# A change to a kernel

A Trainium2 kernel in raw Bass. Each change is traced through the code before it is run; then its result is given, and at the end why.

## The inputs

From the reference program:

~~~python
D_MODEL = 2048
BATCH = 1
SEQ = 512
DEPTH = 1
DEC_BATCH = 1
DEC_SEQ = 256
PAST_LEN = 128
ATTN_HEADS = 16
ATTN_HEAD_DIM = 128
ATTN_WIDTH = ATTN_HEADS * ATTN_HEAD_DIM
DILATED_PATTERNS = ((128, 1), (512, 4), (2048, 16))
N_BUCKETS = 32
BUCKET_MAX_DIST = 1024
SSM_HEADS = 32
SSM_HEAD_DIM = 64
SSM_WIDTH = SSM_HEADS * SSM_HEAD_DIM
SSM_GROUPS = 4
SSM_HEADS_PER_GROUP = SSM_HEADS // SSM_GROUPS
SSM_STATE = 128
CONV_WIDTH = 5
CHUNK = 128
CONV_CH = SSM_WIDTH + 2 * SSM_GROUPS * SSM_STATE
MIX_WIDTH = ATTN_WIDTH + SSM_WIDTH
IN_COLS = 4 * ATTN_WIDTH + SSM_WIDTH + CONV_CH + 2 * SSM_HEADS
EPS = 1e-6
kernel_name = "hybrid_dilated_attn_ssd_encoder"
_drawn_inputs = setup_inputs
def setup_inputs(seed: int = 0) -> dict:
    key = jax.random.key(seed)
    ks = jax.random.split(key, 16)
    f32 = jnp.float32
    dt0 = jnp.exp(jax.random.uniform(ks[8], (DEPTH, SSM_HEADS), f32) * (math.log(0.1) - math.log(0.001))
                  + math.log(0.001))
    dt1 = jnp.exp(jax.random.uniform(ks[9], (DEPTH, SSM_HEADS), f32) * (math.log(0.1) - math.log(0.001))
                  + math.log(0.001))
    return {
        "x_prompt": jax.random.normal(ks[0], (BATCH, SEQ, D_MODEL), f32),
        "x_sample": jax.random.normal(ks[1], (DEC_BATCH, DEC_SEQ, D_MODEL), f32),
        "pre_norm_g": 1.0 + 0.1 * jax.random.normal(ks[2], (DEPTH, D_MODEL), f32),
        "w_in": jax.random.normal(ks[3], (DEPTH, D_MODEL, IN_COLS), f32) * D_MODEL ** -0.5,
        "rel_bias_table": 0.5 * jax.random.normal(ks[4], (N_BUCKETS, ATTN_HEADS), f32),
        "attn_norm_g": 1.0 + 0.1 * jax.random.normal(ks[5], (DEPTH, ATTN_WIDTH), f32),
        "conv_w": jax.random.normal(ks[6], (DEPTH, CONV_WIDTH, CONV_CH), f32) * CONV_WIDTH ** -0.5,
        "conv_b": 0.02 * jax.random.normal(ks[7], (DEPTH, CONV_CH), f32),
        "dt_bias_fwd": dt0 + jnp.log(-jnp.expm1(-dt0)),
        "dt_bias_bwd": dt1 + jnp.log(-jnp.expm1(-dt1)),
        "a_log_fwd": jnp.log(jax.random.uniform(ks[10], (DEPTH, SSM_HEADS), f32, 1.0, 16.0)),
        "a_log_bwd": jnp.log(jax.random.uniform(ks[11], (DEPTH, SSM_HEADS), f32, 1.0, 16.0)),
        "d_skip": 1.0 + 0.1 * jax.random.normal(ks[12], (DEPTH, SSM_HEADS), f32),
        "ssm_norm_g": 1.0 + 0.1 * jax.random.normal(ks[13], (DEPTH, SSM_WIDTH), f32),
        "w_out": jax.random.normal(ks[14], (DEPTH, MIX_WIDTH, D_MODEL), f32) * MIX_WIDTH ** -0.5,
        "post_norm_g": 1.0 + 0.1 * jax.random.normal(ks[15], (DEPTH, D_MODEL), f32),
    }
def setup_inputs(seed=0):
    import zlib
    import numpy as np
    out = dict(_drawn_inputs(seed))
    spreads = {}
    factors = {'conv_b': 2.956}
    for name, (base, spread) in spreads.items():
        noise = np.random.default_rng([zlib.crc32(name.encode()), seed]).standard_normal(out[name].shape)
        drawn = base * np.exp(spread * noise) if base else spread * noise
        out[name] = __import__('jax').numpy.asarray(drawn.astype(out[name].dtype))
    for name, factor in factors.items():
        out[name] = (out[name] * factor).astype(out[name].dtype)
    return out
~~~

## The kernel

This version passes the check below. Parts that the changes do not touch are left out, as marked.

~~~python
import math
from contextlib import ExitStack
import numpy as np
import concourse.bass as bass
from concourse import mybir
P = 128
D_MODEL = 2048
SEQ, DEC_SEQ = 512, 256
T = SEQ + DEC_SEQ
HEADS, HEAD_DIM = 16, 128
WINDOWS = ((128, 1), (512, 4), (2048, 16))
N_BUCKETS, BUCKET_MAX_DIST = 32, 1024
SSM_HEADS, SSM_GROUPS = 32, 4
Q_SCALE = HEAD_DIM ** -0.5
# ... lines 15 to 18 left out
KT = D_MODEL // P
TT = T // P
PCH = SEQ // P
HALF_T = T // 2
KC = 4
NCH = KT // KC
SSM_TILES = 16
COL_Q, COL_K, COL_V, COL_ZA, COL_ZS, COL_XS, COL_B, COL_C, COL_DT = (
    0, 2048, 4096, 6144, 8192, 10240, 12288, 12800, 13312)
LOOP_COLS = (COL_Q, COL_K)
END_COLS = (COL_ZA + 15 * 128, COL_ZS + 15 * 128)
Q, K = range(2)
TILES = len(LOOP_COLS)
# ... lines 32 to 47 stand in the diff
}
CONV_TILES = PRO_TILES + WIN
NC = CONV_TILES * NCH
HK = KT // 2
HP = 14
HTOT = NP * HP
# ... lines 54 to 96 left out
def encoder(nc, x_prompt, x_sample, pre_g, w_in, rel_table, attn_g, conv_w, conv_b, dtb_f, dtb_b,
# ... lines 98 to 103 left out
    with ctx:
# ... lines 105 to 111 left out
        def sem(name):
            return ctx.enter_context(nc.semaphore(name))
        h_hi = sb("h_hi", [P, KT * T], f32r)
        h_lo_at = place[0]
        h_lo = sb("h_lo", [P, KT * T], f32r)
        h_lo_f = nc.alloc_sbuf_tensor_at("h_lo_f", [P, KT * T], f32, offset=h_lo_at)
# ... lines 118 to 121 left out
        q_hi, q_lo, k_hi, k_lo = (sb(n, [P, T], f32r) for n in ("q_hi", "q_lo", "k_hi", "k_lo"))
        raw_qk = nc.alloc_sbuf_tensor_at("raw_qk", [P, 4 * T], f32, offset=qk_at)
# ... lines 124 to 235 left out
        x_squared, x_ms, x_root, x_rinv, x_scaled = (sem(n) for n in (
            "x_squared", "x_ms", "x_root", "x_rinv", "x_scaled"))
        cols_ready, cols_read, brow_ready, brow_read = (sem(n) for n in (
            "cols_ready", "cols_read", "brow_ready", "brow_read"))
        table_ones = sem("table_ones")
        w_zeroed = sem("w_zeroed")
        xt_done, h_hi_done, h_lo_done = sem("xt_done"), sem("h_hi_done"), sem("h_lo_done")
        w_in_s = [sem(f"w_in{c}") for c in range(NCH)]
        w_hi_done, w_lo_done, w_used = sem("w_hi_done"), sem("w_lo_done"), sem("w_used")
        raw_in = [sem(f"raw_in_{n}") for n in "abcd"]
        wsum_done, half_done, snap_done, comb_done, c21_done = (sem(n) for n in (
            "wsum_done", "half_done", "snap_done", "comb_done", "c21_done"))
        c1_out, c2_out, win_out = sem("c1_out"), sem("c2_out"), [sem(f"win_out{i}") for i in range(2)]
        y12_out, y12_in, y12_back = sem("y12_out"), sem("y12_in"), sem("y12_back")
        t_sum, t_hi_done, t_lo_done = sem("t_sum"), sem("t_hi_done"), sem("t_lo_done")
# ... lines 251 to 256 stand in the diff
        dt_log, dt_out, dtt_ready, dt_exp_arg, dt_exp, a_exp, adt_ready = (sem(n) for n in (
            "dt_log", "dt_out", "dtt_ready", "dt_exp_arg", "dt_exp", "a_exp", "adt_ready"))
        cum_ready, loc_read, rows_read, coef_exp, coef_done = (sem(n) for n in (
            "cum_ready", "loc_read", "rows_read", "coef_exp", "coef_done"))
        rows_stored = sem("rows_stored")
        strip_in, decay_in, er_in, cb_in = sem("strip_in"), sem("decay_in"), sem("er_in"), sem("cb_in")
        scores_ready, sscores_ready, pt_ready, pts_ready, pv_ready, vt_ready = (sem(n) for n in (
            "scores_ready", "sscores_ready", "pt_ready", "pts_ready", "pv_ready", "vt_ready"))
        biased, negmax, probs_exp, normed, pt_out, pt_lo_done, pts_out, pts_lo_done, v_lo_done = (sem(n) for n in (
            "biased", "negmax", "probs_exp", "normed", "pt_out", "pt_lo_done", "pts_out", "pts_lo_done", "v_lo_done"))
        o_out, o_sq, att_gated, ua_stored, vt_out = (sem(n) for n in (
            "o_out", "o_sq", "att_gated", "ua_stored", "vt_out"))
        conved, xs_silu, xt_ready, xt_out, xsc_done, decay_arg, decay_exp, wmat_done = (sem(n) for n in (
            "conved", "xs_silu", "xt_ready", "xt_out", "xsc_done", "decay_arg", "decay_exp", "wmat_done"))
        off_ready, off_read, diag_ready, diag_read, y_gated, ys_stored = (sem(n) for n in (
            "off_ready", "off_read", "diag_ready", "diag_read", "y_gated", "ys_stored"))
        dve_seq = sem("dve_seq")
        u_first_in, w2_piece_hi, w2_piece_lo = sem("u_first_in"), sem("w2_piece_hi"), sem("w2_piece_lo")
        u_in, w2_in = sem("u_in"), [sem(f"w2_in{i}") for i in range(2)]
        g_in = sem("g_in")
        usq_added = sem("usq_added")
        usq_done, m_hi_done, m_lo_done, w2_hi_done, w2_lo_done = (sem(n) for n in (
            "usq_done", "m_hi_done", "m_lo_done", "w2_hi_done", "w2_lo_done"))
        ssum_ready, stat_ready, stat_read, r_root, r_ready, part_ready, acc_added = (sem(n) for n in (
            "ssum_ready", "stat_ready", "stat_read", "r_root", "r_ready", "part_ready", "acc_added"))
        xb_in = [sem(f"xb_in{i}") for i in range(XB)]
        fin_sq, fin_ms, fin_root, fin_done, y_out = (sem(n) for n in (
            "fin_sq", "fin_ms", "fin_root", "fin_done", "y_out"))
        w_rows = w_in[0].rearrange("(k p) n -> p k n", p=P)
# ... lines 286 to 298 stand in the diff
        def _(sp):
# ... lines 300 to 321 left out
            def load_w(n, col, c, rows=None):
                k0 = (c if rows is None else rows) * KC
                src = w_rows[:, k0:k0 + KC, ds(col, P)]
                sp.wait_ge(w_lo_done, n - NCH + 1)
                sp.dma_start(w_raw[:, c, :].rearrange("p (k n) -> p k n", k=KC), src).then_inc(w_in_s[c], 16)
# ... lines 327 to 352 left out
            def load_raw(q, p, kind, after=None, count=None):
                kh, n = divmod(q, 2)
                dst = (raw_a, raw_b, raw_c, raw_d)[q]
                pitch, cols, _ = PAIR_KINDS[kind]
                src = w_rows[:, kh * HK:(kh + 1) * HK, ds(p * pitch + cols[n], P)]
                if after is not None:
                    sp.wait_ge(after, count)
                sp.dma_start(dst.rearrange("p (k n) -> p k n", k=HK), src).then_inc(raw_in[q], 16)
            def store_c1(p, kind):
                pitch, _, rows = PAIR_KINDS[kind]
                dst = zx_scr[ds(p * pitch + rows[0], P), :]
                sp.wait_ge(comb_done, 3 * p + 3)
                sp.dma_start(dst, c1_buf).then_inc(c1_out, 16)
            def store_c2(p, kind):
                pitch, _, rows = PAIR_KINDS[kind]
                dst = zx_scr[ds(p * pitch + rows[1], P), :]
                sp.wait_ge(c21_done, p + 1)
                sp.dma_start(dst, c2_buf).then_inc(c2_out, 16)
            def pair_transfers(p, before, this, after):
                if before is not None:
                    store_c2(p - 1, before)
                load_raw(0, p + 1, after, wsum_done, 4 * p + 4)
                load_raw(1, p + 1, after, w_lo_done, half_of(p, 10))
# ... lines 376 to 390 stand in the diff
            with sp.Fori(XS_P + 1, Z_P - 1) as p:
                pair_transfers(p, "xs", "xs", "xs")
            pair_transfers(Z_P - 1, "xs", "xs", "z")
            pair_transfers(Z_P, "xs", "z", "z")
            with sp.Fori(Z_P + 1, NP - 1) as p:
                pair_transfers(p, "z", "z", "z")
            store_c2(NP - 2, "z")
            sp.wait_ge(half_done, HTOT - HP + 4)
# ... lines 399 to 411 stand in the diff
                    j, c = divmod(m, NCH)
                    load_w(chunk_of(a + 1, m), a * P + (P + LOOP_COLS[j]), c)
            for m in range(IT_CHUNKS):
                j, c = divmod(m, NCH)
# ... lines 416 to 418 left out
            sp.wait_ge(sscores_ready, HEADS)
            sp.dma_start(raw_qk[:, :].rearrange("p (k t) -> p k t", k=GRP),
                         u_scr[g0 * P:(g0 + GRP) * P, :].rearrange("(k p) t -> p k t", p=P)).then_inc(u_first_in, 16)
            sp.wait_ge(conved, HEADS)
            sp.wait_ge(vt_ready, 2 * HEADS)
            sp.wait_ge(pv_ready, 2 * HEADS)
            sp.dma_start(w2_first.rearrange("p (k n) -> p k n", k=GRP),
                         w2_rows[:, g0:g0 + GRP, 0:NBW]).then_inc(w2_in[0], 16)
            sp.wait_ge(w_lo_done, NC + HTOT + IT_CHUNKS * (HEADS + 1))
            sp.dma_start(w2_second.rearrange("p (k n) -> p k n", k=GRP),
                         w2_rows[:, g0:g0 + GRP, NBW:2 * NBW]).then_inc(w2_in[1], 16)
            sp.wait_ge(ua_stored, 16 * HEADS)
            sp.wait_ge(ys_stored, 16 * SSM_TILES)
            sp.wait_ge(m_lo_done, GRP)
            sp.wait_ge(w2_lo_done, 1)
            def load_u(s):
# ... lines 435 to 438 left out
                sp.dma_start(u_raw.rearrange("p (k t) -> p k t", k=GRP),
                             u_scr[g0 * P:(g0 + GRP) * P, :].rearrange("(k p) t -> p k t", p=P)).then_inc(u_in, 16)
# ... lines 441 to 465 left out
            for t in range(TT):
                dst = y_prompt[0, t * P:(t + 1) * P, :] if t < PCH else y_sample[0, (t - PCH) * P:(t - PCH + 1) * P, :]
# ... lines 468 to 474 left out
        def _(pe):
# ... lines 476 to 615 left out
            with pe.Fori(0, SSM_GROUPS - 1) as g:
                bc_tiles(g + 1, g)
            QK_PASSES = ((q_hi, k_hi), (q_hi, k_lo), (q_lo, k_hi))
# ... lines 619 to 624 stand in the diff
                    for t in range(PCH):
                        for n, (q, k) in enumerate(QK_PASSES):
# ... lines 627 to 629 left out
                if a is not None and s == 1:
# ... lines 631 to 636 left out
                    last.then_inc(sscores_ready, 1)
# ... lines 638 to 695 left out
                if a is not None and s == 7:
                    pe.wait_ge(off_read, 2 * a + 1)
                    pe.wait_ge(wmat_done, a + 1)
                    for c in range(TT):
                        b, o = (5, c) if c < PCH else (6, c - PCH)
                        for h in range(2):
                            last = nc.tensor.matmul(
                                ps[64 * h:64 * h + 64, b, o * P:(o + 1) * P],
                                x_tok[:, c * P + 64 * h:c * P + 64 * h + 64],
# ... lines 705 to 711 stand in the diff
                    for half, bank in ((0, 5), (1, 6)):
                        for q in range(3):
# ... lines 714 to 724 left out
            def block_half(p, pp, n, bank, hh, hl, start, last):
                pe.wait_ge(w_lo_done, half_of(p, n) + 1)
# ... lines 727 to 745 left out
            y11, y21, y22 = ((of_h(h_hi, *kt), of_h(h_lo, *kt)) for kt in ((0, 0), (1, 0), (1, 1)))
            t4 = (of_h(h_hi, 0, 1), of_h(h_lo, 0, 1))
            t1, t2, t3 = ((of_t(t_hi, r), of_t(t_lo, r)) for r in range(3))
            def pair(p, pp):
# ... lines 750 to 755 stand in the diff
                    pe.wait_ge(tile_out, CONV_TILES)
                block_product(p, pp, 1, 2, t1, True)
                pe.wait_ge(snap_done, 3 * p + 1)
                if first:
                    pe.wait_ge(t_lo_done, 3)
                block_product(p, pp, 2, 0, t2, False)
                block_product(p, pp, 3, 1, y21, True)
                pe.wait_ge(snap_done, 3 * p + 3)
                block_product(p, pp, 4, 0, t3, False)
                block_product(p, pp, 5, 2, y22, False)
                pe.wait_ge(comb_done, 3 * p + 2)
                block_product(p, pp, 6, 0, t4, False, (4, 5) if first else ())
            pair(0, 0)
            pair(1, 1)
# ... lines 770 to 786 stand in the diff
            with pe.Fori(1, HEADS // 2) as g:
                iteration(2 * g, 0, 2 * g - 1)
# ... lines 789 to 797 left out
            def sums_of_squares(step):
                pe.wait_ge(ssum_ready, step + 1)
# ... lines 800 to 808 left out
            def out_step(step):
                if step:
                    if step <= ATT_STEP:
                        sums_of_squares(step)
                    pe.wait_ge(m_lo_done, GRP * step + GRP)
# ... lines 814 to 821 left out
            for s in range(IT_CHUNKS):
                j, c = divmod(s, NCH)
                gemm_chunk(chunk_of(HEADS, s), tile_of(HEADS, j), parity_of(0, j), c)
                if s < 6:
                    slot(s, HEADS - 1, None)
            slot(6, HEADS - 1, None)
# ... lines 828 to 836 stand in the diff
                            w[0][:, k * NBW:(k + 1) * NBW],
# ... lines 838 to 841 left out
            pe.wait_ge(off_read, 2 * HEADS)
            part(0, 0, 4, 4)
            pe.wait_ge(diag_read, HEADS)
# ... lines 845 to 849 left out
        def _(act):
# ... lines 851 to 891 left out
            for n in range(2 * KT):
# ... lines 893 to 899 left out
                nc.scalar.activation(h_hi[:, o:o + HALF_T], ps[:, 2 + n % TURN, 0:HALF_T], ACT.Copy,
                                     scale=pre_cols[:, k:k + 1]).then_inc(h_hi_done, 1)
# ... lines 902 to 1006 left out
            def load_xs(i):
                row = (i + ZX_XS) * P
                act.dma_start(xs_raw[:, 2:2 + SEQ], zx_scr[row:row + P, 0:SEQ]).then_inc(xs_in, 16)
                act.dma_start(xs_raw[:, 6 + SEQ:6 + T], zx_scr[row:row + P, SEQ:T]).then_inc(xs_in, 16)
            def square_first(k):
                if k == 1:
                    act.wait_ge(u_first_in, 16)
                    act.wait_ge(biased, 6 * HEADS)
                    act.wait_ge(y_gated, HEADS - 1)
# ... lines 1016 to 1018 left out
            def store_att(a):
                act.wait_ge(att_gated, a + 1)
                act.dma_start(u_scr[a * P:(a + 1) * P, :], oT).then_inc(ua_stored, 16)
            def store_y(a):
                act.wait_ge(y_gated, a + 1)
                act.dma_start(u_scr[(a + HEADS) * P:(a + HEADS + 1) * P, :], y).then_inc(ys_stored, 16)
# ... lines 1025 to 1030 stand in the diff
                    load_zx(za, ZX_ZA, 0, za_in)
                    load_zx(zs, ZX_ZS, 0, zs_in)
# ... lines 1033 to 1052 left out
                if a is not None and s == 2:
                    for b in range(PCH):
# ... lines 1055 to 1064 stand in the diff
                    nc.scalar.activation(pTs_hi[:, :], ps[:, 4, :], ACT.Copy).then_inc(pts_out, 1)
                    if i is None:
# ... lines 1067 to 1076 left out
                    nc.scalar.activation(oT[:, 0:SEQ], ps[:, 5, :], ACT.Copy).then_inc(o_out, 1)
                    exp_of_decays(a)
                if a is not None and s == 4:
                    act.wait_ge(pv_ready, 2 * a + 2)
                    nc.scalar.activation(oT[:, SEQ:T], ps[:, 6, 0:DEC_SEQ], ACT.Copy).then_inc(o_out, 1)
                    if i is not None:
                        load_zx(vT, ZX_V, i, v_in)
                if a is not None and s == 4:
                    for half, bank in ((0, 7), (1, 4)):
                        act.wait_ge(xt_ready, 2 * a + half + 1)
                        nc.scalar.activation(x_tok[:, half * HALF_T:(half + 1) * HALF_T], ps[:, bank, 0:HALF_T],
                                             ACT.Copy).then_inc(xt_out, 1)
# ... lines 1089 to 1095 stand in the diff
                                             ACT.Copy).then_inc(vt_out, 1)
                    if i + 2 < HEADS:
# ... lines 1098 to 1106 left out
            def t_hi_of(n, dst, src):
                act.wait_ge(t_sum, n)
                nc.scalar.activation(dst, src, ACT.Copy).then_inc(t_hi_done, 1)
# ... lines 1110 to 1134 left out
            for s in range(2 * WIN):
# ... lines 1136 to 1145 left out
                if s % 2:
                    w = s // 2
                    tile_ready(PRO_TILES + w)
                    if w >= 2:
                        act.wait_ge(win_out[w % 2], 16 * (w // 2))
                    tile_into(PRO_TILES + w, (1 + w) % 2, win_buf[w % 2])
                    act.wait_ge(tile_out, PRO_TILES + w + 1)
# ... lines 1153 to 1159 stand in the diff
            def pair(p, pp):
                first = isinstance(p, int) and p == 0
                for n in range(3 if first else 0, HP):
                    half_hi(p, pp, n)
                    if n == 2 and not first:
                        c21_of(p - 1, 1 - pp)
                    if n == 4:
                        if not first:
                            act.wait_ge(c1_out, 16 * p)
                        snapshot(p, pp, 0, 2, c1_buf[:, 0:HALF_T])
                    if n == 6:
                        if not first:
                            act.wait_ge(c2_out, 16 * p)
                        else:
                            act.wait_ge(win_out[1], 16 * (WIN // 2))
                        snapshot(p, pp, 2, 4, c2_buf[:, HALF_T:T])
# ... lines 1176 to 1188 stand in the diff
                act.wait_ge(half_done, HTOT - HP + last_in_slot + 1)
                nc.scalar.activation(w_hi[:, m, :], w_raw[:, m, :], ACT.Copy).then_inc(w_hi_done, 1)
# ... lines 1191 to 1194 left out
            nc.scalar.activation(h_block(h_hi, 0, 1), stage[:, T_HI[0]:T_HI[0] + HT].rearrange("p (k t) -> p k t", t=HALF_T), ACT.Copy
                                 ).then_inc(y12_back, 1)
# ... lines 1197 to 1203 stand in the diff
            iteration(0, 0, None)
            for i in range(1, HEADS):
# ... lines 1206 to 1214 left out
            def split_first_parts(k):
# ... lines 1216 to 1220 left out
                nc.scalar.activation(m_hi[0][:, k * T:(k + 1) * T], u_first[k], ACT.Copy,
                                     scale=mix_cols[:, kt:kt + 1]).then_inc(m_hi_done, 1)
# ... lines 1223 to 1238 left out
            def m_split(s, k):
# ... lines 1240 to 1244 left out
                nc.scalar.activation(m_hi[s % 2][:, k * T:(k + 1) * T], u_raw[:, k * T:(k + 1) * T], ACT.Copy,
                                     scale=mix_cols[:, kt:kt + 1]).then_inc(m_hi_done, 1)
# ... lines 1247 to 1272 left out
        def _(dve):
            seq = [0, 0]
            def did(ins):
                ins.then_inc(dve_seq, 1)
                seq[1] += 1
            def settle():
                dve.wait_ge(dve_seq, seq[0] + seq[1])
# ... lines 1280 to 1292 left out
            def split_lo(n, c):
                dve.wait_ge(w_hi_done, n + 1)
                nc.vector.tensor_tensor(w_lo[:, c, :], w_raw[:, c, :], w_hi[:, c, :].bitcast(f32), ALU.subtract
                                        ).then_inc(w_lo_done, 1)
# ... lines 1297 to 1328 left out
            def convolve(dst, src, tap, bias, done):
                W = T + 4
                did(nc.vector.tensor_scalar(dst[:, 0:W], src[:, 0:W], tap(0), bias, ALU.mult, ALU.add))
                for k in range(1, CONV_W):
                    settle()
                    ins = nc.vector.scalar_tensor_tensor(dst[:, 0:W], src[:, k:k + W], tap(k), dst[:, 0:W],
# ... lines 1335 to 1355 left out
            def cb_out(g, sample):
                own = cb[:, PAIRS * P:].rearrange("p (d c n) -> p d c n", d=2, c=TT)
                for bank in ((4,) if sample else (4, 5, 6, 7)):
                    dve.wait_ge(pcb_ready, 5 * g + (5 if sample else bank - 3))
                    srcs = (PCH, PCH + 1) if sample else (bank - 4,)
                    for sc in srcs:
                        base = (sc - PCH) * DEC_SEQ if sample else 0
                        first = PCH if sample else 0
# ... lines 1364 to 1374 left out
            def dt_and_adt():
# ... lines 1376 to 1402 left out
                nc.vector.scalar_tensor_tensor(
                    per_chunk(adt), per_chunk(dt_nat), -1.0,
                    a_row.unsqueeze(1).broadcast_to([P, TT, 64]), ALU.mult, ALU.mult).then_inc(adt_ready, 1)
            def locs_and_coefs():
                dve.wait_ge(cum_ready, 1)
                dve.wait_ge(dt_log, 1)
                for d in range(2):
                    nc.vector.tensor_tensor(by_head(loc_cols)[:, d], by_chunk(ps[:, 4, 0:W6])[:, d],
                                            by_chunk(log_dt)[:, d], ALU.subtract).then_inc(loc_read, 1)
                dve.wait_ge(coef_exp, 1)
                for d, lc, sc0, n, pair0 in RUNS:
                    tt(coef4[:, pair0:pair0 + n], coef4[:, pair0:pair0 + n],
                       by_chunk(dt_nat)[:, d, sc0:sc0 + n], ALU.mult)
                for h in range(2):
                    part = slice(64 * h, 64 * h + 64)
# ... lines 1418 to 1423 stand in the diff
                        bc_conv_step(post)
                    for m in (2 * s + 4, 2 * s + 5):
                        split_lo(NCH + 2 * NCH * g + m, m % NCH)
# ... lines 1427 to 1431 left out
                    if post is not None:
                        if s == 1:
                            bc_lo(post)
                        if s == 2:
# ... lines 1436 to 1441 stand in the diff
                if s == 0:
                    biases_out()
# ... lines 1444 to 1456 stand in the diff
                convolve(conv, xs_raw, lambda k: conv_cols[:, 24 * k + a:24 * k + a + 1], convb_cols[:, a:a + 1], conved)
# ... lines 1458 to 1463 left out
            def scaled_x(a):
# ... lines 1465 to 1467 left out
                for pair0, n, src in ((0, 2, heads(x_tok)[:, 0:4:3]), (2, 6, heads(x_tok)),
                                      (8, 3, heads(x_tok)[:, 0:3]), (11, 3, heads(x_tok)[:, 1:4])):
                    at = 2 * PAIRS * a + 2 * pair0
                    ins = nc.vector.tensor_tensor(
# ... lines 1472 to 1485 left out
            def tile_lo(n, parity, lo, hi, scale):
                dve.wait_ge(qk_hi_done, n + 1)
                nc.vector.scalar_tensor_tensor(
                    lo[:, :].rearrange("p (b t) -> p b t", b=2), ps[:, 2 * parity:2 * parity + 2, 0:HALF_T], scale,
                    hi[:, :].bitcast(f32).rearrange("p (b t) -> p b t", b=2), ALU.mult, ALU.subtract
                    ).then_inc(tile_out, 1)
# ... lines 1492 to 1496 left out
            def step(s, a, i, ip=0):
                if a is not None and s == 3:
# ... lines 1499 to 1511 stand in the diff
                        nc.vector.tensor_tensor(v_lo[:, part], ps[:, bank, 0:HALF_T], v_hi[:, part].bitcast(f32), ALU.subtract
# ... lines 1513 to 1515 left out
                if s == 0:
# ... lines 1517 to 1519 left out
                    for t in range(PCH):
                        o = SEQ - P - t * P
                        dve.wait_ge(scores_ready, PCH * a + t + 1)
                        nc.vector.tensor_tensor_reduce(
                            out=probs[:, t * SEQ:(t + 1) * SEQ], in0=ps[:, 4 + t, :], in1=strip[:, o:o + SEQ],
                            scale=1.0, scalar=-3e38, op0=ALU.add, op1=ALU.max,
# ... lines 1526 to 1529 left out
                if s == 1:
# ... lines 1531 to 1537 left out
                    for t in range(2):
                        o = SEQ - P - t * P
                        nc.vector.tensor_tensor_reduce(
                            out=probs_s[:, t * DEC_SEQ:(t + 1) * DEC_SEQ],
                            in0=ps[:, 4, t * DEC_SEQ:(t + 1) * DEC_SEQ], in1=strip[:, o:o + DEC_SEQ],
                            scale=1.0, scalar=-3e38, op0=ALU.add, op1=ALU.max,
# ... lines 1544 to 1597 left out
                if s == 7:
# ... lines 1599 to 1602 left out
                    if i is not None:
                        dve.wait_ge(z_silu, 2 * a + 2)
# ... lines 1605 to 1632 stand in the diff
            for s in range(2 * WIN):
                if s == 0:
# ... lines 1635 to 1674 left out
            def first_pair():
# ... lines 1676 to 1688 left out
                dve.wait_ge(tile_done, CONV_TILES)
# ... lines 1690 to 1699 left out
                nc.vector.tensor_tensor(y21, y21, t_part(t_lo, 1).bitcast(f32), ALU.subtract).then_inc(t_sum, 1)
                halves(10)
                combine(0, 0, 1, 8, 1, c1_buf[:, 0:HALF_T])
# ... lines 1703 to 1710 stand in the diff
                                            ).then_inc(t_lo_done, 1)
            def pair(p, pp):
                for n in range(HP):
                    if n == 2:
                        wsum_e(p)
                        wsum_b(p)
                    if n == 3:
                        wsum_a(p)
                    if n == 8:
                        wsum_c(p)
                    half_lo(p, pp, n)
                    if n == 0:
                        combine(p - 1, 1 - pp, 2, 12, 3, c1_buf[:, HALF_T:T])
                    if n == 10:
                        combine(p, pp, 1, 8, 1, c1_buf[:, 0:HALF_T])
                    if n == 12:
                        combine(p, pp, 0, 10, 2, c2_buf[:, HALF_T:T])
            first_pair()
            pair(1, 1)
# ... lines 1730 to 1745 stand in the diff
            nc.vector.memset(xs_raw[:, 6 + T:8 + T], 0.0).then_inc(pads, 1)
# ... lines 1747 to 1753 stand in the diff
                    split_lo(chunk_of(i, m), m % NCH)
                    if s > 1:
                        step(s, a, i, ip)
# ... lines 1757 to 1759 left out
            def w2_split(u):
                dve.wait_ge(w2_hi_done, u)
                nc.vector.tensor_tensor(w2_lo[w2_slot(u)], w2_raw[u % 2] if u >= 2 else w2_second,
                                        w2_hi[w2_slot(u)].bitcast(f32),
                                        ALU.subtract).then_inc(w2_lo_done, 1)
# ... lines 1765 to 1865 left out
                    finish(n - 1)
# ... lines 1867 to 1873 stand in the diff
    from concourse.bass_utils import run_bass_kernel_spmd
# ... lines 1875 to 1889 left out
~~~

## The check

Each version is built for the chip and then run in the instruction-level simulator with its race detector on. The run must end, and the outputs must be finite and agree with the reference within bounds. A version can fail by a data race, a semaphore race, a deadlock, NaN or inf, wrong values, a read of memory that it has not written, or a refusal by the build. The simulator fills memory that was never written with NaN and refuses most reads of bytes that still belong to an earlier tile. The race detector takes semaphore waits and drains, with what follows from them, as order. Queue order serves between TensorE's matmuls and transposes, except in the row-tile case below; on another engine it does not order a compute instruction's write after an earlier compute instruction's read, whatever the distance. It also counts as data races, when nothing orders them, two engines on one PSUM bank and 32-partition quadrant, reads included; two matmuls from different row tiles of one tiling mode into one bank and quadrant; and two Pool instructions in which different Q7 cores both read or both write the same 16 partitions, the cores being counted from each operand's start partition. A wait on an engine's compute instruction covers its earlier compute instructions. Most reads of SBUF or PSUM bytes last written under another tensor's name are refused, padding included.

## Change 1, to the kernel above

~~~diff
--- before.py
+++ after.py
@@ -32,16 +32,17 @@
 PRO_TILES = 2 * SSM_GROUPS + 1
 PRO_CHUNKS = PRO_TILES * NCH
 IT_CHUNKS = TILES * NCH
-ZX_V, ZX_ZA, ZX_ZS, ZX_XS = 0, 16, 32, 48
-WIN = 4
-V_PAIRS = (16 - WIN) // 2
+ZX_V, ZX_ZA, ZX_ZS, ZX_XS, ZX_Q = 0, 16, 32, 48, 64
+WIN = 3
+V_PAIRS = (16 - WIN - 1) // 2
 XS_PAIRS = 8
-XS_P, Z_P = V_PAIRS, V_PAIRS + XS_PAIRS
+XS_P, Z_P = 1 + V_PAIRS, 1 + V_PAIRS + XS_PAIRS
 NP = Z_P + HEADS - 1
 LAST_PP = (NP - 1) % 2
 FIRST_ORDER = (2, 3, 0, 1)
 PAIR_KINDS = {
-    "v": (2 * P, tuple(COL_V + (WIN + n) * P for n in range(2)), tuple((ZX_V + WIN + n) * P for n in range(2))),
+    "vq": (P, (COL_V + WIN * P, COL_Q), ((ZX_V + WIN) * P, ZX_Q * P)),
+    "v": (2 * P, tuple(COL_V + (WIN + n - 1) * P for n in range(2)), tuple((ZX_V + WIN + n - 1) * P for n in range(2))),
     "xs": (2 * P, tuple(COL_XS + (n - 2 * XS_P) * P for n in range(2)),
            tuple((ZX_XS + n - 2 * XS_P) * P for n in range(2))),
     "z": (P, (COL_ZA - Z_P * P, COL_ZS - Z_P * P), ((ZX_ZA - Z_P) * P, (ZX_ZS - Z_P) * P)),
@@ -251,6 +252,7 @@
         v_in, xs_in, za_in, zs_in, z_silu = (sem(n) for n in ("v_in", "xs_in", "za_in", "zs_in", "z_silu"))
         qk_hi_done = sem("qk_hi_done")
         tile_done, tile_out = sem("tile_done"), sem("tile_out")
+        q0_in, q0_out = sem("q0_in"), sem("q0_out")
         pads = sem("pads")
         bc_conved, bc_silu, bc_hi_done, bc_lo_done, pcb_ready, pcb_read, cb_stored = (sem(n) for n in (
             "bc_conved", "bc_silu", "bc_hi_done", "bc_lo_done", "pcb_ready", "pcb_read", "cb_stored"))
@@ -286,13 +288,14 @@
         w2_rows = w_out[0].rearrange("(k p) n -> p k n", p=P)
         win_chunk = lambda m: PRO_CHUNKS + m
         half_of = lambda p, n: NC + HP * p + n
-        chunk_of = lambda i, m: NC + HTOT + IT_CHUNKS * i + m
-        tile_of = lambda i, j: CONV_TILES + TILES * i + j
-        parity_of = lambda ip, j: (LAST_PP + TILES * ip + j) % 2
-        bank_of = lambda pp, b: 3 * ((pp + 1) % 2) + b
+        chunk_of = lambda i, m: NC + HTOT - NCH + IT_CHUNKS * i + m
+        tile_of = lambda i, j: CONV_TILES - 1 + TILES * i + j
+        parity_of = lambda ip, j: (j + 1) % 2
+        bank_of = lambda pp, b: 3 * pp + b
         h_block = lambda t, kh, th: t[:, kh * HK * T:(kh + 1) * HK * T].rearrange(
             "p (k t) -> p k t", t=T)[:, :, th * HALF_T:(th + 1) * HALF_T]
         t_block = lambda r: stage[:, T_LO[r]:T_LO[r] + HT].rearrange("p (k t) -> p k t", t=HALF_T)
+        v_step = lambda i: 7 if isinstance(i, int) and i == 0 else 5
         n_slot = lambda n, pp: (n + 2 * pp) % NCH
         block = ctx.enter_context(nc.Block())
         @block.sync
@@ -376,15 +379,16 @@
                 load_raw(2, p + 1, after, w_lo_done, half_of(p, 12))
                 load_raw(3, p + 1, after, w_lo_done, half_of(p, 14))
                 store_c1(p, this)
-            load_raw(1, 0, "v")
-            load_raw(3, 0, "v")
+            load_raw(1, 0, "vq")
+            load_raw(3, 0, "vq")
             sp.wait_ge(rows_stored, 48)
             sp.wait_ge(cb_stored, 16 * SSM_GROUPS)
-            load_raw(0, 0, "v")
-            sp.wait_ge(win_out[0], 16 * (WIN // 2))
-            load_raw(2, 0, "v")
-            pair_transfers(0, None, "v", "v")
-            with sp.Fori(1, XS_P - 1) as p:
+            load_raw(0, 0, "vq")
+            sp.wait_ge(win_out[0], 16 * ((WIN + 1) // 2))
+            load_raw(2, 0, "vq")
+            pair_transfers(0, None, "vq", "v")
+            pair_transfers(1, "vq", "v", "v")
+            with sp.Fori(2, XS_P - 1) as p:
                 pair_transfers(p, "v", "v", "v")
             pair_transfers(XS_P - 1, "v", "v", "xs")
             pair_transfers(XS_P, "v", "xs", "xs")
@@ -399,13 +403,12 @@
             for q in range(2):
                 at = (T_HI, T_LO)[q][0]
                 sp.dma_start(stage[:, at:at + HT], y12_scr[q * P:(q + 1) * P, :]).then_inc(y12_in, 16)
-            for m in range(IT_CHUNKS):
-                j, c = divmod(m, NCH)
-                if m == 2:
+            for c in range(NCH):
+                if c == 2:
                     store_c1(NP - 1, "z")
                     sp.wait_ge(c1_out, 16 * NP)
-                load_w(chunk_of(0, m), LOOP_COLS[j], c, rows=FIRST_ORDER[c] if j == Q else c)
-                if m == 3:
+                load_w(chunk_of(0, NCH + c), COL_K, c, rows=FIRST_ORDER[c])
+                if c == 3:
                     store_c2(NP - 1, "z")
             with sp.Fori(0, HEADS - 1) as a:
                 for m in range(IT_CHUNKS):
@@ -619,6 +622,8 @@
             def slot(s, a, i):
                 if a is not None and s == 0:
                     pe.wait_ge(tile_out, tile_of(a, K) + 1)
+                    if isinstance(a, int) and a == 0:
+                        pe.wait_ge(q0_out, 1)
                     pe.wait_ge(v_lo_done, 2 * a + 2)
                     if not isinstance(a, int) or a > 0:
                         pe.wait_ge(diag_read, a)
@@ -705,7 +710,7 @@
                                 decay[:, h * T + c * P:h * T + (c + 1) * P], start=True, stop=True)
                         if c in (PCH - 1, TT - 1):
                             last.then_inc(diag_ready, 1)
-                if i is not None and s == 5:
+                if i is not None and s == v_step(i):
                     pe.wait_ge(v_in, 16 * i + 16)
                     if a is not None:
                         pe.wait_ge(o_out, 2 * a + 2)
@@ -750,6 +755,8 @@
                 first = isinstance(p, int) and p == 0
                 if not (isinstance(p, int) and p < 2):
                     pe.wait_ge(c21_done, p - 1)
+                if first:
+                    pe.wait_ge(tile_out, CONV_TILES - 1)
                 block_product(p, pp, 0, 0, y11, True)
                 if first:
                     pe.wait_ge(t_lo_done, 1)
@@ -770,17 +777,15 @@
             with pe.Fori(1, NP // 2) as g:
                 pair(2 * g, 0)
                 pair(2 * g + 1, 1)
-            pair(NP - 1, LAST_PP)
             def iteration(i, ip, a):
-                for s in range(IT_CHUNKS):
+                for s in range(NCH if a is None else 0, IT_CHUNKS):
                     j, c = divmod(s, NCH)
-                    if a is None and s == 2:
+                    if a is None and c == 2:
                         pe.wait_ge(y12_back, 2)
-                    if a is None and s == NCH:
                         pe.wait_ge(c21_done, NP)
                         pe.wait_ge(comb_done, 3 * NP)
                     gemm_chunk(chunk_of(i, s), tile_of(i, j), parity_of(ip, j), c,
-                               FIRST_ORDER if a is None and j == Q else range(NCH))
+                               FIRST_ORDER if a is None else range(NCH))
                     slot(s, a, i)
             iteration(0, 0, None)
             iteration(1, 1, 0)
@@ -828,9 +833,9 @@
             for k in range(GRP):
                 pe.wait_ge(m_lo_done, k + 1)
                 pe.wait_ge(w2_piece_lo, k + 1)
-                for t in range(4):
+                for t in ((2, 3, 0, 1) if k == 0 else range(4)):
                     if k == 0 and t % 2 == 0:
-                        pe.wait_ge(tile_out, tile_of(HEADS, t // 2) + 1)
+                        pe.wait_ge(tile_out, tile_of(HEADS, 1 - t // 2) + 1)
                     for p, (m, w) in enumerate(((m_hi, w2_hi), (m_hi, w2_lo), (m_lo, w2_hi))):
                         last = nc.tensor.matmul(
                             ps[:, t, :], m[0][:, k * T + t * P:k * T + (t + 1) * P],
@@ -1025,6 +1030,7 @@
             def step(s, a, i, ip=0):
                 if a is None and s == 0:
                     act.wait_ge(pads, 3)
+                    act.dma_start(raw_qk[:, T:2 * T], zx_scr[ZX_Q * P:(ZX_Q + 1) * P, :]).then_inc(q0_in, 16)
                     load_zx(vT, ZX_V, 0, v_in)
                     load_xs(0)
                     load_strip(0)
@@ -1055,10 +1061,12 @@
                         act.wait_ge(pt_ready, 4 * a + b + 1)
                         nc.scalar.activation(pT_hi[:, b * SEQ:(b + 1) * SEQ], ps[:, 4 + b, :], ACT.Copy
                                              ).then_inc(pt_out, 1)
-                if i is not None and s == 3:
+                if a is None and s == 5:
+                    act.wait_ge(q0_in, 16)
+                    nc.scalar.activation(q_hi[:, :], raw_qk[:, T:2 * T], ACT.Copy, scale=Q_SCALE).then_inc(qk_hi_done, 1)
+                if a is not None and i is not None and s == 3:
                     tile_ready(tile_of(i, Q))
-                    if a is not None:
-                        act.wait_ge(sscores_ready, a + 1)
+                    act.wait_ge(sscores_ready, a + 1)
                     tile_hi(parity_of(ip, Q), q_hi, Q_SCALE)
                 if a is not None and s == 3:
                     act.wait_ge(pts_ready, a + 1)
@@ -1089,7 +1097,7 @@
                     act.wait_ge(o_out, 2 * a + 2)
                     act.wait_ge(xs_silu, a + 1)
                     nc.scalar.activation(sqT[:, 0:T], oT, ACT.Square).then_inc(o_sq, 1)
-                if i is not None and s == 5:
+                if i is not None and s == v_step(i):
                     for half, bank in ((0, 5), (1, 6)):
                         act.wait_ge(vt_ready, 2 * i + half + 1)
                         nc.scalar.activation(v_hi[:, half * HALF_T:(half + 1) * HALF_T], ps[:, bank, 0:HALF_T],
@@ -1153,7 +1161,7 @@
                     act.dma_start(zx_scr[w * P:(w + 1) * P, :], win_buf[w % 2]).then_inc(win_out[w % 2], 16)
                 if s == 2:
                     t_hi_of(1, t_hi[0][:, :], stage[:, T_LO[0]:T_LO[0] + HT])
-                if s == 5:
+                if s == 4:
                     act.wait_ge(cb_stored, 16 * SSM_GROUPS)
                     t_hi_of(2, t_hi[2][:, :], stage[:, T_LO[2]:T_LO[2] + HT])
                     t_hi_of(3, t_hi[1][:, :], stage[:, T_LO[1]:T_LO[1] + HT])
@@ -1176,13 +1184,14 @@
                     if n == 8:
                         snapshot(p, pp, 0, 6, c1_buf[:, HALF_T:T])
                     if first and n == 13:
-                        t_hi_of(4, h_block(h_hi, 0, 1), h_block(h_lo_f, 0, 1))
+                        for q in range(2):
+                            ks = slice(q * HK // 2, (q + 1) * HK // 2)
+                            t_hi_of(4, h_block(h_hi, 0, 1)[:, ks, :], h_block(h_lo_f, 0, 1)[:, ks, :])
             pair(0, 0)
             pair(1, 1)
             with act.Fori(1, NP // 2) as g:
                 pair(2 * g, 0)
                 pair(2 * g + 1, 1)
-            pair(NP - 1, LAST_PP)
             def split_first(m):
                 last_in_slot = [n for n in range(HP) if n_slot(n, LAST_PP) == m][-1]
                 act.wait_ge(w_in_s[m], 16 * CONV_TILES + 16)
@@ -1197,7 +1206,9 @@
             split_first(2)
             split_first(3)
             def iteration(i, ip, a):
-                for s in range(IT_CHUNKS):
+                if a is None:
+                    step(0, a, i, ip)
+                for s in range(NCH if a is None else 0, IT_CHUNKS):
                     m = s + NCH
                     split_hi(chunk_of(i, m), m % NCH, tile_of(i, m // NCH))
                     step(s, a, i, ip)
@@ -1418,6 +1429,9 @@
                     did(copy(skip_cols[part, :], skip_row[part, :].rearrange("p (t h) -> p h t", h=2)[:, h, :]))
                 dve.wait_ge(loc_read, 2)
                 settle()
+            def block_sum(dst, kh, th):
+                did(nc.vector.tensor_tensor(dst, h_block(h_hi, kh, th).bitcast(f32), h_block(h_lo, kh, th).bitcast(f32),
+                                            ALU.add))
             def bc_steps(g, post):
                 for s in range(4):
                     if post is not None and s == 0:
@@ -1436,6 +1450,15 @@
                             cb_out(post, False)
                         if s == 3:
                             cb_out(post, True)
+                    if g == SSM_GROUPS - 1:
+                        if s == 1:
+                            dve.wait_ge(rows_stored, 48)
+                            block_sum(t_block(0), 0, 0)
+                        if s == 2:
+                            block_sum(t_block(2), 0, 1)
+                        if s == 3:
+                            settle()
+                            nc.vector.tensor_tensor(t_block(0), t_block(2), t_block(0), ALU.subtract).then_inc(t_sum, 1)
             for s in range(2):
                 for m in (2 * s + 4, 2 * s + 5):
                     split_lo(m, m % NCH)
@@ -1444,13 +1467,8 @@
                 if s == 1:
                     zero_pads()
             bc_steps(0, None)
-            BC_SEQ = 12
-            start = seq[1]
-            with dve.Fori(0, SSM_GROUPS - 1) as g:
-                seq[:] = [start + BC_SEQ * g, 0]
+            for g in range(SSM_GROUPS - 1):
                 bc_steps(g + 1, g)
-                assert seq[1] == BC_SEQ, seq[1]
-            seq[:] = [0, start + BC_SEQ * (SSM_GROUPS - 1)]
             last_g = SSM_GROUPS - 1
             def convolve_xs(a):
                 dve.wait_ge(xs_in, 32 * a + 32)
@@ -1499,13 +1517,17 @@
                     dve.wait_ge(pts_out, a + 1)
                     nc.vector.tensor_tensor(pTs_lo[:, :], ps[:, 4, :], pTs_hi[:, :].bitcast(f32), ALU.subtract
                                             ).then_inc(pts_lo_done, 1)
-                if i is not None and s == 3:
+                if a is None and s == 5:
+                    dve.wait_ge(qk_hi_done, 1)
+                    nc.vector.scalar_tensor_tensor(q_lo[:, :], raw_qk[:, T:2 * T], Q_SCALE, q_hi[:, :].bitcast(f32),
+                                                   ALU.mult, ALU.subtract).then_inc(q0_out, 1)
+                if a is not None and i is not None and s == 3:
                     tile_lo(2 * i, parity_of(ip, Q), q_lo, q_hi, Q_SCALE)
                 if i is not None and s == 7:
                     tile_lo(2 * i + 1, parity_of(ip, K), k_lo, k_hi, 1.0)
                 if a is not None and s == 4:
                     scaled_x(a)
-                if i is not None and s == 5:
+                if i is not None and s == v_step(i):
                     for half, bank in ((0, 5), (1, 6)):
                         part = slice(half * HALF_T, (half + 1) * HALF_T)
                         dve.wait_ge(vt_out, 2 * i + half + 1)
@@ -1605,28 +1627,19 @@
                     else:
                         dve.wait_ge(tile_out, tile_of(HEADS, 1) + 1)
                     nc.vector.tensor_tensor(y, y, zs, ALU.mult).then_inc(y_gated, 1)
-            def block_sum(dst, kh, th):
-                did(nc.vector.tensor_tensor(dst, h_block(h_hi, kh, th).bitcast(f32), h_block(h_lo, kh, th).bitcast(f32),
-                                            ALU.add))
             def t_lo_of(n, dst, src, hi):
                 dve.wait_ge(t_hi_done, n)
                 nc.vector.tensor_tensor(dst, src, hi.bitcast(f32), ALU.subtract).then_inc(t_lo_done, 1)
             def t_part(t, r):
                 return t[r][:, :].rearrange("p (k t) -> p k t", t=HALF_T)
             def t_step(s):
-                if s == 1:
-                    dve.wait_ge(rows_stored, 48)
-                    block_sum(t_block(0), 0, 0)
-                    block_sum(t_block(2), 0, 1)
-                    settle()
-                    nc.vector.tensor_tensor(t_block(0), t_block(2), t_block(0), ALU.subtract).then_inc(t_sum, 1)
-                if s == 4:
+                if s == 3:
                     block_sum(t_block(1), 1, 1)
                     settle()
                     nc.vector.tensor_tensor(t_block(2), t_block(1), t_block(2), ALU.subtract).then_inc(t_sum, 1)
                     dve.wait_ge(t_sum, 2)
                     nc.vector.tensor_tensor(t_block(1), t_block(1), t_block(0), ALU.subtract).then_inc(t_sum, 1)
-                if s == 5:
+                if s == 4:
                     dve.wait_ge(t_sum, 3)
                     t_lo_of(1, t_part(t_lo, 0), t_block(0), t_part(t_hi, 0))
                     t_lo_of(2, t_part(t_lo, 2), t_block(2), t_part(t_hi, 2))
@@ -1703,8 +1716,8 @@
                 halves(11, 12)
                 combine(0, 0, 0, 10, 2, c2_buf[:, HALF_T:T])
                 halves(13)
-                dve.wait_ge(t_hi_done, 4)
                 for q in range(2):
+                    dve.wait_ge(t_hi_done, 4 + q)
                     k0, k1 = q * HK // 2, (q + 1) * HK // 2
                     nc.vector.tensor_tensor(h_block(h_lo, 0, 1)[:, k0:k1, :], y21[:, k0:k1, :],
                                             h_block(h_hi, 0, 1)[:, k0:k1, :].bitcast(f32), ALU.subtract
@@ -1730,16 +1743,15 @@
             with dve.Fori(1, NP // 2) as g:
                 pair(2 * g, 0)
                 pair(2 * g + 1, 1)
-            pair(NP - 1, LAST_PP)
-            split_lo(chunk_of(0, 0), 0)
+            split_lo(chunk_of(0, NCH + 0), 0)
             combine(NP - 1, LAST_PP, 2, 12, 3, c1_buf[:, HALF_T:T])
-            split_lo(chunk_of(0, 1), 1)
+            split_lo(chunk_of(0, NCH + 1), 1)
             dve.wait_ge(half_done, HTOT)
             dve.wait_ge(y12_in, 32)
             copy(h_block(h_lo, 0, 1), stage[:, T_LO[0]:T_LO[0] + HT].rearrange("p (k t) -> p k t", t=HALF_T)
                  ).then_inc(y12_back, 1)
-            split_lo(chunk_of(0, 2), 2)
-            split_lo(chunk_of(0, 3), 3)
+            split_lo(chunk_of(0, NCH + 2), 2)
+            split_lo(chunk_of(0, NCH + 3), 3)
             dve.wait_ge(y12_back, 2)
             nc.vector.memset(xs_raw[:, 0:2], 0.0)
             nc.vector.memset(xs_raw[:, 2 + SEQ:6 + SEQ], 0.0)
@@ -1747,7 +1759,7 @@
             dve.wait_ge(c2_out, 16 * NP)
             did(nc.vector.memset(osq_sum[:, :], 0.0))
             def iteration(i, ip, a):
-                for s in range(IT_CHUNKS):
+                for s in range(NCH if a is None else 0, IT_CHUNKS):
                     m = s + NCH
                     if s <= 1:
                         step(s, a, i, ip)
@@ -1867,7 +1879,7 @@
             finish(len(LAST_ORDER) - 1)
 _INS = ["x_prompt", "x_sample", "pre_norm_g", "w_in", "rel_bias_table", "attn_norm_g", "conv_w", "conv_b",
         "dt_bias_fwd", "dt_bias_bwd", "a_log_fwd", "a_log_bwd", "d_skip", "ssm_norm_g", "w_out", "post_norm_g"]
-_SCRATCH = [("zx_scr", (64 * 128, 768)), ("y12_scr", (2 * 128, 3072)), ("u_scr", (2 * 16 * 128, 768)), ("brow_scr", (16, 1024)), ("strip_scr", (16 * 128, 896)),
+_SCRATCH = [("zx_scr", (65 * 128, 768)), ("y12_scr", (2 * 128, 3072)), ("u_scr", (2 * 16 * 128, 768)), ("brow_scr", (16, 1024)), ("strip_scr", (16 * 128, 896)),
             ("loc_scr", (64, 768)), ("er_scr", (64, 768)), ("cb_scr", (4 * 128, PAIRS * 128 + 2 * 768))]
 def kernel(**inputs):
     import concourse.bacc as bacc
~~~

### Trace

1. Hunks in order.
 - Constants: WIN 4→3, V_PAIRS stays 6, XS_P 6→7, Z_P 14→15, NP 29→30, LAST_PP 0→1; new kind "vq" and DRAM row block ZX_Q.
 - New semaphores q0_in and q0_out.
 - `chunk_of` loses NCH, `tile_of` loses 1, `parity_of` becomes (j+1)%2, `bank_of` becomes 3*pp+b; `v_step` added.
 - SP: first raw loads and pair kinds change; four K chunks replace eight first chunks.
 - PE: q0_out wait, v transposes at v_step, tile_out wait in pair, odd tail pair removed, iteration 0 runs s=4..7, final bank order changes.
 - ACT: DMA of the Q row into `raw_qk[:, T:2 * T]`, q_hi from it, t_hi_of in two halves, s 5→4.
 - DVE: block sums moved into bc_steps, Fori unrolled, q_lo from raw_qk, t_step shifts, iteration 0 shortened.
 - zx_scr grows to 65*128 rows.

2. Do the columns still cover every tile? Windows give V 0..2. Pair 0 "vq" gives V 3 and Q 0. Pairs 1..6 "v" give (WIN+n-1)+2p: p=1 gives 4,5 and p=6 gives 14,15. xs pairs 7..14 start at tile 0, z pairs 15..29 give 0..14, and END_COLS take 15. The SP sequence 0, 1, Fori 2..5, 6, 7, Fori 8..13, 14, 15, Fori 16..28 covers the same kinds. ZX_Q*P + 128 = 65*128 fits the enlarged scratch.

3. Does the pair loop close without the tail? NP//2 = 15, so Fori(1, 15) runs pairs 2..29 after 0 and 1. LAST_PP=1 matches pair 29.

4. Windows and banks. w=0,1,2 use parity 1,0,1, so banks 2-3, 0-1, 2-3. Pair 0 now uses banks 0,1,2: product 0 in bank 0 has `pe.wait_ge(tile_out, CONV_TILES - 1)`, which covers w=1, and `pe.wait_ge(tile_out, CONV_TILES)` precedes product 1 in bank 2. win_out[0] gets two stores, and `16 * ((WIN + 1) // 2)` = 32 matches; win_out[1] gets one, matching `16 * (WIN // 2)` = 16.

5. K tile of head 0 in banks 0,1 while pair 28 (pp=0) used banks 0..2: could it overwrite values still being read? The gemm follows w_lo_done of its first chunk; DVE makes that after `combine(p - 1, ...)` in pair 29 and after w_hi_done, which ACT makes after c21_of(28). Pair 29 uses 3..5, and the waits on c21_done NP and comb_done 3*NP at c==2 come before the v transposes to banks 5,6 at s=7. Ordered.

6. split_first with LAST_PP=1: the last n for slots 0..3 is 10,11,12,13; load_w for c waits w_lo_done NC+HTOT-3+c, that is, the same n. The w_in_s count 16*CONV_TILES+16 matches one load after the conv tiles.

7. The t chain. t_sum 1 now comes from bc_steps(3,2), 2 and 3 from t_step(3), 4 once in first_pair. Both `t_hi_of(4, ...)` calls wait for 4 and make t_hi_done 4 and 5; DVE waits `4 + q`. The write of t_block(2) after its earlier read by the first subtraction is covered by settle() on a later DVE instruction. The seq count accumulates plainly once the Fori is unrolled. Whether stage bytes overlap the bc conv buffers of group 3 depends on left-out lines.

8. q0. The Q row was stored by store_c2(0); ACT waited `c2_out, 16 * p` in later pairs, so the DRAM read is ordered. q_hi is read from raw_qk after q0_in 16; DVE waits qk_hi_done 1, writes q_lo, and PE waits q0_out 1 before head 0's scores. K then takes qk_hi_done 2, as tile_lo(1) expects. What else occupies `raw_qk[:, T:2 * T]` just beforehand is not visible.

9. Now the constants not rewritten when chunks were dropped. Does every absolute count on w_lo_done still exist? In numbers: NC = 12*4 = 48, HTOT = 30*14 = 420, IT_CHUNKS = 8, HEADS = 16. Increments come from split_lo and half_lo: 48 conv, 420 halves, then chunks from `chunk_of(0, NCH)` = 468 up to `chunk_of(HEADS, 7)` = 48+420-4+128+7 = 599. The total is 600: 468 + 4 (K of head 0) + 15*8 + 8 (end tiles).

10. SP contains, untouched by any hunk, `sp.wait_ge(w_lo_done, NC + HTOT + IT_CHUNKS * (HEADS + 1))` = 468 + 136 = 604. Before the change the chunks were 16*8 + 8 = 136 past NC+HTOT, so it was exactly the final count. Now the final count is four short. Could another instruction add the four? The w2 splits increment `w2_lo_done` and the first part has its own `w2_piece_lo`; split_lo(n, c) waits for w_hi_done n+1, so its n tracks the real count, and no chunk 600..603 is loaded: load_w ends at chunk_of(HEADS, 7). Nothing closes this.

11. Consequence: SP stops before the DMA of w2_second. Then w2_in[1] is never raised, and `w2_split(1)`, which subtracts from w2_second, has no data. SP also never reaches load_u or the output loop over TT, so the run cannot end.

12. Other remaining counts: `tile_of(HEADS, 1 - t // 2)` with K parity 0 in banks 0,1 and Q parity 1 in 2,3 agrees with order (2,3,0,1): t=2 waits for tile 0 and t=0 for tile 1. `split_hi(chunk_of(0,8), 0, tile_of(0,2))` expects 14 loads in slot 0: 12+1+1. Consistent.

13. Weighing: the unreachable 604 on SP is certain on every schedule. Possible overlaps behind left-out placements (stage, raw_qk) are unproven and would be races. The forecast is that the run hangs with SP waiting on w_lo_done at 600.

Verdict before the run: it deadlocks (chance of passing: 4 in 100).

### Result

The version deadlocked.

~~~text
DeadlockException: Deadlock detected!
simulate(): machine quiescent with 7 timeline(s) still parked — deadlock:
  The program has branches, so an instruction said to be still to come may never run.
  Core 0: SP is stuck at I-645 (DMACopy, kernel.py:431): w_lo_done (Sem130) is 600 and must be >= 604. Everything found on this core that adds to it has run; DVE I-11853 (TensorTensor, kernel.py:1306) is the last in program order.
  Core 0: PL is stuck at I-12773 (EventSemaphore): barrier_Pool_Activation_PE_DVE_SP_gather (Sem96) is 0 and must be >= 4. ACT I-12764 (Drain, just after kernel.py:1282) would add 1, but comes 175 instructions after I-8917, where ACT is stuck; 3 more instructions would add to it.
  Core 0: PE is stuck at I-4300 (EventSemaphore, just before kernel.py:798): w2_lo_done (Sem233) is 0 and must be >= 1. DVE I-11918 (TensorTensor, kernel.py:1774) would add 1, but DVE is stuck at it; 30 more instructions would add to it.
  Core 0: ACT is stuck at I-8917 (Activation, kernel.py:1224): w2_in1 (Sem226) is 0 and must be >= 16. SP I-645 (DMACopy, kernel.py:431) would add 16, but SP is stuck at it; 15 more instructions would add to it.
  Core 0: DVE is stuck at I-11918 (TensorTensor, kernel.py:1774): w2_hi_done (Sem232) is 0 and must be >= 1. ACT I-8917 (Activation, kernel.py:1224) would add 1, but ACT is stuck at it; 30 more instructions would add to it.
~~~

## Trying a fix

Steps 9 to 11 hold the fault. The message has SP at `kernel.py:431` with `w_lo_done` at 600 and 604 required. The new `chunk_of` drops NCH = 4 chunks, but SP's total kept them. ACT waits on `w2_in1`, DVE on `w2_hi_done` and PE on `w2_lo_done`, all behind that DMA.

~~~diff
--- before.py
+++ after.py
@@ -428,5 +428,5 @@
             sp.dma_start(w2_first.rearrange("p (k n) -> p k n", k=GRP),
                          w2_rows[:, g0:g0 + GRP, 0:NBW]).then_inc(w2_in[0], 16)
-            sp.wait_ge(w_lo_done, NC + HTOT + IT_CHUNKS * (HEADS + 1))
+            sp.wait_ge(w_lo_done, chunk_of(HEADS + 1, 0))
             sp.dma_start(w2_second.rearrange("p (k n) -> p k n", k=GRP),
                          w2_rows[:, g0:g0 + GRP, NBW:2 * NBW]).then_inc(w2_in[1], 16)
~~~

`chunk_of(HEADS + 1, 0)` is 48 + 420 - 4 + 136 = 600, exactly the number of splits, so the wait still covers the last one before `w2_second` is loaded. No other printed wait spells this total out; the rest go through `chunk_of` or `tile_of`. The remaining risk is in the final phase, which never ran: the changed bank order, or a stale count in a left-out line, could show there. Passing is more likely than not. Chance of passing: 82 in 100.

The patched version passed the check.

The run confirms that a wait for 600 lets the kernel finish in the simulator; it was not run on a chip. The patch cures the fault, drops nothing and adds no order. "The rest go through `chunk_of` or `tile_of`" is false: `load_raw` waits on `w_lo_done` through `half_of`. The "changed bank order" had likely run before PE stopped, since its printed loop has no `w2_lo_done` wait. No other printed place needs mending.

## Why change 1 failed

The rule that decides the case, from the code and the message, is that a wait above the total of its increments never passes. Before the change `NC` = 52 and `HTOT` = 406, so the last count was 458 + 136 = 594, equal to the wait. Nothing but that equality protected it.

A chip would hang too: the Trainium skill's page on debugging hangs names unsatisfiable semaphore waits as a usual cause.

The trace in hindsight. The forecast was right. Steps 9 and 10 decided it, and step 11 traced the consequence to `w2_in[1]`.

Steps 7 and 8 left open what else lies in the stage bytes and in `raw_qk[:, T:2 * T]`, because the placements are left out. The patched version keeps those lines and passed the race detector, which settles the doubt for the check only. The 14 loads in step 12 rest on the body of `split_hi`, which is left out. Step 13 named no second certain fault, and the run of the patched version showed none.

To carry over. When a change drops iterations from a pipeline and re-bases its index helper, search for every wait that spells the final count out from the raw constants, and compare each with the recounted total of increments.
